# A change to a kernel

A Trainium2 kernel in Tile. Each change is traced through the code before it is run; then its result is given, and at the end why.

## The inputs

From the reference program:

~~~python
D_MODEL = 2048
BATCH = 1
SEQ = 256
DEPTH = 1
HEAD_DIM = 128
MLA_HEADS = D_MODEL // (2 * HEAD_DIM)
MOBA_HEADS = D_MODEL // (2 * HEAD_DIM)
MLA_NOPE = 128
MLA_ROPE = 64
MLA_V = 128
KV_RANK = 512
MOBA_BLOCK = 256
MOBA_TOPK = 3
Q_CHUNK = 128
MOBA_Q_CHUNK = 64
PLE_DIM = 256
ROPE_THETA = 10000.0
EPS = 1e-6
NEG = -1e30
D_FF = -(-8 * D_MODEL // (3 * 256)) * 256
MLA_Q_COLS = MLA_HEADS * (MLA_NOPE + MLA_ROPE)
MOBA_W = MOBA_HEADS * HEAD_DIM
MLA_OUT = MLA_HEADS * MLA_V
MIX_WIDTH = MLA_OUT + MOBA_W
IN_COLS = MLA_Q_COLS + KV_RANK + MLA_ROPE + 3 * MOBA_W
kernel_name = "hybrid_mla_moba_parallel_heads"
_drawn_inputs = setup_inputs
def setup_inputs(seed: int = 0) -> dict:
    key = jax.random.key(seed)
    ks = jax.random.split(key, 20)
    f32 = jnp.float32
    def w(k, shape, fan_in):
        return jax.random.normal(k, shape, f32) * (fan_in ** -0.5)
    def gain(k, shape):
        return 1.0 + 0.02 * jax.random.normal(k, shape, f32)
    x = jax.random.normal(ks[0], (BATCH, SEQ, D_MODEL), f32)
    p = jax.random.normal(ks[1], (DEPTH, BATCH, SEQ, PLE_DIM), f32)
    positions = jnp.broadcast_to(jnp.arange(SEQ, dtype=jnp.int32)[None, :], (BATCH, SEQ))
    return {
        "x": x,
        "p": p,
        "positions": positions,
        "attn_norm": gain(ks[2], (DEPTH, D_MODEL)),
        "w_in": w(ks[3], (DEPTH, D_MODEL, IN_COLS), D_MODEL),
        "kv_norm": gain(ks[4], (DEPTH, KV_RANK)),
        "w_ukv": w(ks[5], (DEPTH, KV_RANK, MLA_HEADS * (MLA_NOPE + MLA_V)), KV_RANK),
        "w_o": w(ks[6], (DEPTH, MIX_WIDTH, D_MODEL), MIX_WIDTH),
        "ffn_norm": gain(ks[7], (DEPTH, D_MODEL)),
        "w_gate": w(ks[8], (DEPTH, D_MODEL, D_FF), D_MODEL),
        "w_up": w(ks[9], (DEPTH, D_MODEL, D_FF), D_MODEL),
        "w_down": w(ks[10], (DEPTH, D_FF, D_MODEL), D_FF),
        "ple_norm": gain(ks[11], (DEPTH, D_MODEL)),
        "w_ple_gate": w(ks[12], (DEPTH, D_MODEL, D_MODEL), D_MODEL),
        "w_ple_proj": w(ks[13], (DEPTH, PLE_DIM, D_MODEL), PLE_DIM),
        "final_norm": gain(ks[14], (D_MODEL,)),
    }
def setup_inputs(seed=0):
    import zlib
    import numpy as np
    out = dict(_drawn_inputs(seed))
    spreads = {}
    factors = {'attn_norm': 8.0, 'kv_norm': 8.0, 'ffn_norm': 4.21, 'ple_norm': 8.0, 'final_norm': 2.786}
    for name, (base, spread) in spreads.items():
        noise = np.random.default_rng([zlib.crc32(name.encode()), seed]).standard_normal(out[name].shape)
        drawn = base * np.exp(spread * noise) if base else spread * noise
        out[name] = __import__('jax').numpy.asarray(drawn.astype(out[name].dtype))
    for name, factor in factors.items():
        out[name] = (out[name] * factor).astype(out[name].dtype)
    return out
~~~

## The kernel

This version passes the check below.

~~~python
from contextlib import ExitStack
import concourse.bass as bass
import concourse.tile as tile
from concourse import mybir
from concourse._compat import with_exitstack
F32 = mybir.dt.float32
F32R = mybir.dt.float32r
BF = mybir.dt.bfloat16
I32 = mybir.dt.int32
AF = mybir.ActivationFunctionType
ALU = mybir.AluOpType
AX = mybir.AxisListType
PSUM = bass.MemoryType.PSUM
SEQ, D = 256, 2048
NT = SEQ // 128
KD = D // 128
HM, HB = 8, 8
NOPE, ROPE, DH = 128, 64, 128
RANK, PLE, DFF = 512, 256, 5632
C_KV = HM * (NOPE + ROPE)
C_PE = C_KV + RANK
C_QB = C_PE + ROPE
C_KB = C_QB + HB * DH
C_VB = C_KB + HB * DH
EPS = 1e-6
NEG = -1e30
MAGIC = 12582912.0
TWO_PI = 6.283185307179586
@with_exitstack
def kernel_body(ctx, tc, x, p, positions, attn_norm, w_in, kv_norm, w_ukv, w_o, ffn_norm,
                             w_gate, w_up, w_down, ple_norm, w_ple_gate, w_ple_proj, final_norm,
                             inv_freq, out):
    nc = tc.nc
    ctx.enter_context(tc.manual_schedule())
    const = ctx.enter_context(tc.tile_pool(name="const", bufs=1))
    wpool = ctx.enter_context(tc.tile_pool(name="wpool", bufs=3))
    big = ctx.enter_context(tc.tile_pool(name="big", bufs=1))
    work = ctx.enter_context(tc.tile_pool(name="work", bufs=2))
    small = ctx.enter_context(tc.tile_pool(name="small", bufs=2))
    psum = ctx.enter_context(tc.tile_pool(name="psum", bufs=1, space=PSUM))
    bank = [psum.tile([128, 512], F32, name=f"bank{i}") for i in range(8)]
    B = {"acc": bank[0:4], "rot": bank[4:8], "next": 0}
    def obank():
        b = B["rot"][B["next"] % len(B["rot"])]
        B["next"] += 1
        return b
    def swap_banks():
        n, rot = B["next"] % len(B["rot"]), B["rot"]
        B["acc"], B["rot"], B["next"] = rot[n:] + rot[:n], B["acc"], 0
    aT = [big.tile([128, KD, SEQ], F32R, name=f"aT{i}") for i in range(2)]
    xt = big.tile([128, NT, D], F32, name="x", tag="xh")
    x_v = x.rearrange("b (t q) d -> q (b t) d", q=128)
    def load_x(dst, c0, c1):
        nc.sync.dma_start(dst[:, :, c0:c1], x_v[:, :, c0:c1])
    jp = const.tile([128, 128], I32, name="jp")
    nc.gpsimd.iota(jp, pattern=[[1, 128]], base=0, channel_multiplier=-1)
    tabs = big.tile([128, 1152], F32, name="tabs", tag="tabs")
    cos, sin = (tabs[:, i:i + 128].rearrange("q (t f) -> q t f", t=NT) for i in (0, 128))
    kpeT, mask, inv, growa, growb = tabs[:, 256:512], tabs[:, 512:896], tabs[:, 896:960], tabs[0:16, 1024:1152], tabs[0:36, 1024:1152]
    nc.sync.dma_start(growa, attn_norm.rearrange("o (k q) -> (o k) q", q=128))
    load_x(xt, 0, 256)
    posi = const.tile([128, NT], I32, name="posi")
    def load_small():
        nc.gpsimd.tensor_copy(inv[:, 0:1], xt[:, 0, 256:257])
        nc.gpsimd.dma_start(inv, bass.AP(tensor=inv_freq.tensor, offset=inv_freq.offset, ap=[[0, 128], [1, 64]]))
        nc.gpsimd.dma_start(posi, positions.rearrange("o (t q) -> q (o t)", q=128))
        for g, r0, n in ((kv_norm, 0, 4), (ffn_norm, 4, 16), (ple_norm, 20, 16)):
            nc.gpsimd.dma_start(growb[r0:r0 + n], g.rearrange("o (k q) -> (o k) q", q=128))
    warm = const.tile([128, 1], F32, name="warm0")
    nc.vector.memset(warm, 0.0)
    nc.scalar.copy(warm, warm)
    ident = const.tile([128, 128], F32, name="ident")
    nc.vector.tensor_scalar(ident, jp, 0.0, None, op0=ALU.is_equal)
    nc.vector.memset(mask[:, 128:256], 0.0)
    nc.vector.tensor_scalar(mask[:, 0:128], jp, 0.0, NEG, op0=ALU.is_gt, op1=ALU.mult)
    nc.vector.tensor_scalar(mask[:, 256:384], jp, 0.0, NEG, op0=ALU.is_gt, op1=ALU.mult)
    gain = const.tile([128, 52], F32, name="gain")
    def gains(rows, c0):
        n = rows.shape[0]
        b = obank()
        nc.tensor.transpose(b[:, 0:n], rows, ident[:n, :n])
        nc.vector.tensor_copy(gain[:, c0:c0 + n], b[:, 0:n])
    zero = work.tile([128, 512], BF, name="junk", tag="junk")
    nc.vector.memset(zero, 0.0)
    def warm_up(n):
        wb = obank()
        for _ in range(n):
            nc.tensor.matmul(wb, zero[:, 0:128], zero, start=True, stop=True)
    warm_up(4)
    gains(growa, 0)
    G_ATT, G_KV, G_FFN, G_PLE = 0, 16, 20, 36
    def split_psum(hi, lo, ps, scale=None):
        if scale is None:
            nc.scalar.copy(hi, ps)
            nc.vector.tensor_tensor(lo, ps, hi.bitcast(F32), op=ALU.subtract)
        else:
            nc.scalar.mul(hi, ps, scale)
            nc.vector.scalar_tensor_tensor(lo, ps, scale, hi.bitcast(F32), op0=ALU.mult, op1=ALU.subtract)
    def act_transpose(src, k0, g0, dst, kd0=None, scaled=False, sums=None):
        kd0 = k0 if kd0 is None else kd0
        part = src[:, :, k0 * 128:k0 * 128 + 256]
        if scaled:
            part = S["nrm"][:, (k0 // 2) % 2]
        b = obank()
        for i in range(2):
            for t in range(NT):
                nc.tensor.transpose(b[:, (2 * i + t) * 128:(2 * i + t + 1) * 128],
                                    part[:, t, i * 128:(i + 1) * 128], ident)
        if sums is None:
            for i in range(2):
                split_psum(dst[0][:, kd0 + i, :], dst[1][:, kd0 + i, :], b[:, i * 256:(i + 1) * 256],
                           gain[:, g0 + k0 + i:g0 + k0 + i + 1])
            return
        whole, some = S["nrm"][:, 2], S["nrm"][:, 3]
        for i in range(2):
            nc.scalar.mul(whole[:, i], b[:, i * 256:(i + 1) * 256], gain[:, g0 + k0 + i:g0 + k0 + i + 1])
        split_psum(dst[0][:, kd0:kd0 + 2, :], dst[1][:, kd0:kd0 + 2, :], whole)
        a11, a21, a12, a22 = (whole[:, i, t * 128:(t + 1) * 128] for i in range(2) for t in range(2))
        some = some.rearrange("q a (b c) -> q (a b) c", b=2)[:, 0:3]
        tt = nc.vector.tensor_tensor
        tt(some[:, 0], a21, a22, op=ALU.add)
        tt(some[:, 1], some[:, 0], a11, op=ALU.subtract)
        tt(some[:, 2], a21, a11, op=ALU.subtract)
        tt(sums[2], a12, some[:, 1], op=ALU.subtract)
        split_psum(sums[0], sums[1], some)
    def square_sum(src, acc):
        junk = work.tile([128, 512], BF, name="junk", tag="junk")
        nc.scalar.activation(junk[:, :src.shape[-1]], src, AF.Square, accum_out=acc)
    def make_rstd(ss, n, name):
        nt = ss.shape[1]
        v = small.tile([128, nt], F32, name="rs_v", tag="rs_v")
        nc.vector.tensor_reduce(v, ss, axis=AX.X, op=ALU.add)
        nc.vector.tensor_scalar(v, v, 1.0 / n, EPS, op0=ALU.mult, op1=ALU.add)
        s = small.tile([128, nt], F32, name="rs_s", tag="rs_s")
        nc.scalar.activation(s, v, AF.Sqrt)
        y = small.tile([128, nt], F32, name="rs_y", tag="rs_y")
        nc.vector.reciprocal(y, s)
        e = small.tile([128, nt], F32, name="rs_e", tag="rs_e")
        nc.vector.tensor_tensor(e, y, y, op=ALU.mult)
        nc.vector.tensor_tensor(e, e, v, op=ALU.mult)
        nc.vector.tensor_scalar(e, e, -0.5, 1.5, op0=ALU.mult, op1=ALU.add)
        r = const.tile([128, nt], F32, name=name)
        nc.vector.tensor_tensor(r, y, e, op=ALU.mult)
        return r
    units = []
    class Unit:
        pass
    def group(name, srcs, ks, chunks, lhs, evac, pool=None, singles=0, per=2, sums=None, sevens=(), adding=(),
              order=None, swap=False, bank0=0, deep=False):
        pairs = [ks[i:i + 1] for i in range(singles)] + [ks[i:i + per] for i in range(singles, len(ks), per)]
        st = {"banks": None, "begun": set()}
        for i, pr in enumerate(pairs):
            u = Unit()
            u.name, u.srcs, u.ks, u.chunks, u.lhs, u.st = name, srcs, pr, chunks, lhs, st
            u.first, u.last, u.evac, u.pool = i == 0, i == len(pairs) - 1, evac, pool
            u.order = order or [(c, t) for c in range(len(chunks)) for t in range(NT)]
            u.idx, u.store, u.again = i, None, None
            u.strassen, u.sevens_first, u.sevens_end = i in sevens, i in sevens[:1], i in sevens[-1:]
            u.mixed, u.sums, u.swap, u.bank0, u.deep, u.adding = len(sevens) > 0, sums, swap, bank0, deep, i in adding
            units.append(u)
    raw = {}
    RING = 12
    raws = [wpool.tile([128, 2048], F32, name=f"raw{i}", tag=f"raw{i}", bufs=1) for i in range(3)]
    ring = [wpool.tile([128, RING * 512], F32R, name=f"ring{p}", tag=f"ring{p}", bufs=1) for p in "hl"]
    more = []
    asking = [-1]
    def load(i):
        if i >= len(units) or units[i].again or i in raw:
            return
        u = units[i]
        u.asked = asking[0]
        n = sum(c1 - c0 for _, c0, c1 in u.srcs)
        nk = len(u.ks)
        if u.raw >= len(raws):
            raws.append(big.tile([128, 2048], F32, name=f"raw{u.raw}", tag=f"f1{'hl'[u.raw - 3]}"))
        r = raws[u.raw][:, 0:nk * n].rearrange("q (k c) -> q k c", k=nk)
        o = 0
        for w, c0, c1 in u.srcs:
            k0 = u.ks[0]
            nc.sync.dma_start(r[:, :, o:o + c1 - c0],
                              w[k0 * 128:(k0 + nk) * 128, c0:c1].rearrange("(k q) c -> q k c", q=128))
            o += c1 - c0
        raw[i] = r
    class Job:
        pass
    jobs, turns = [], []
    def plan(wide):
        last, at = {}, 0
        def job(i, kind, kks, places):
            nonlocal at
            u, jb = units[i], Job()
            jb.unit, jb.kind, jb.kks, jb.turn, jb.first = i, kind, kks, len(turns), None
            if u.store:
                jb.wait = len(turns) - 3
            else:
                top = RING + 4 if u.deep else RING
                while at >= top or (at < RING < at + places) or at + places > top:
                    at = 0 if at + 1 >= top else at + 1
                jb.first = at
                jb.wait = max(last.get(x, -1) for x in range(at, at + places))
                for x in range(at, at + places):
                    last[x] = len(turns)
                at += places
            jobs.append(jb)
            return jb
        order = [0, 1, 2]
        for i, u in enumerate(units):
            u.turns = []
            if u.again:
                continue
            if i == wide + 3:
                order = [3, 4] + order
            u.raw = order.pop(0)
            order.append(u.raw)
            nch, nk = len(u.chunks), len(u.ks)
            if u.strassen:
                todo = [[("11 22", (0,), 2)], [("21", (0,), 1)], [("t3 t1", (0,), 2)], [("t2 t4", (0,), 2)]]
            elif u.store or u.adding or not u.mixed:
                todo = [[("", tuple(range(nk)), nk * nch)]]
            else:
                todo = [[("", (kk,), nch)] for kk in range(nk)]
                if u.last:
                    todo = [[x for y in todo for x in y]]
            for t in todo:
                u.turns.append([job(i, *x) for x in t])
                turns.append(i)
    def parts_of(jb):
        u = units[jb.unit]
        if not hasattr(jb, "h"):
            c = sum(b - a for _, a, b in u.srcs)
            n = {"": c * len(jb.kks), "21": 512}.get(jb.kind, 1024)
            if jb.first is None:
                hl = [x.rearrange("q k c -> q (k c)") for x in parts_tile("wf", u.store, (len(jb.kks), c))]
            elif jb.first >= RING:
                if not more:
                    more.extend(big.tile([128, 2048], F32R, name=f"more{p}", tag=f"f2{p}") for p in "hl")
                o = (jb.first - RING) * 512
                hl = [x[:, o:o + n] for x in more]
            else:
                hl = [x[:, jb.first * 512:jb.first * 512 + n] for x in ring]
            jb.h, jb.l = hl
            for j, kk in enumerate(jb.kks if not jb.kind else ()):
                u.parts = getattr(u, "parts", {})
                u.parts[kk] = [x[:, j * c:j * c + c] for x in hl]
        return jb.h, jb.l
    def raw_of(jb):
        f = raw[jb.unit].rearrange("q k c -> q (k c)")
        c = f.shape[1] // len(units[jb.unit].ks)
        c0, c1 = {"11 22": (512, 1536), "21": (1536, 2048), "t3 t1": (0, 1024), "t2 t4": (1024, 2048),
                  "": (jb.kks[0] * c, (jb.kks[-1] + 1) * c)}[jb.kind]
        return f[:, c0:c1]
    def by_row_tile(n, *aps):
        return [x.rearrange("q (k c) -> q k c", k=n) for x in aps]
    def split_hi(jb, c0=0, c1=None, n=1):
        h, l, r = by_row_tile(n, *parts_of(jb), raw_of(jb))
        if units[jb.unit].adding:
            nc.scalar.mul(l, r, -1.0)
            nc.gpsimd.dma_start(l, r, accum_op=ALU.add)
        nc.scalar.copy(h[:, :, c0:c1], r[:, :, c0:c1])
    def split_lo(jb, c0=0, c1=None, n=1):
        if units[jb.unit].adding:
            return
        h, l, r = by_row_tile(n, *parts_of(jb), raw_of(jb))
        tt = nc.vector.tensor_tensor
        tt(l[:, :, c0:c1], r[:, :, c0:c1], h[:, :, c0:c1].bitcast(F32), op=ALU.subtract)
        if jb.kind in ("11 22", "21"):
            f = raw[jb.unit].rearrange("q k c -> q (k c)")
            b12, b11, b22, b21 = (f[:, 512 * j:512 * j + 512] for j in range(4))
            if jb.kind == "11 22":
                tt(b11, b12, b11, op=ALU.subtract)
                tt(b12, b12, b22, op=ALU.subtract)
                tt(b22, b22, b11, op=ALU.subtract)
            else:
                tt(b21, b21, b22, op=ALU.subtract)
    def split(jb):
        split_hi(jb)
        split_lo(jb)
    def three(b, xs, h, l, start, stop):
        xh, xl = xs
        nc.tensor.matmul(b, xh, h, start=start, stop=False)
        nc.tensor.matmul(b, xl, h, start=False, stop=False)
        nc.tensor.matmul(b, xh, l, start=False, stop=stop)
    def take_banks(u):
        banks = u.st["banks"] = u.st["banks"] or {}
        for j, ct in enumerate(u.order):
            if ct not in banks:
                banks[ct] = B["acc"][(j + u.bank0) % 4] if u.pool is None else obank()
    def begins(u, key):
        new = key not in u.st["begun"]
        u.st["begun"].add(key)
        return new
    def product(u, kks):
        end = u.last and kks[-1] == len(u.ks) - 1
        take_banks(u)
        parts = u.parts if not u.again else units[u.again].parts
        for c, t in u.order:
            c0, c1 = u.chunks[c]
            b = u.st["banks"][c, t][:, 0:c1 - c0]
            for kk in kks:
                h, l = parts[kk]
                three(b, u.lhs(u.ks[kk], t), h[:, c0:c1], l[:, c0:c1], begins(u, (c, t)), end and kk == kks[-1])
            if end:
                if u.mixed:
                    us = S["U"][:, t, c0:c1]
                    nc.vector.tensor_tensor(us, us, b, op=ALU.add)
                    u.evac(c, t, c0, c1, us)
                else:
                    u.evac(c, t, c0, c1, b)
        if end and u.mixed:
            B["acc"], B["rot"], B["next"] = u.st["free"], [u.st["banks"][ct] for ct in u.order], 0
        elif end and u.swap:
            swap_banks()
    def seven(u, turn):
        st = u.st
        if turn == 0 and u.sevens_first:
            take_banks(u)
            n = B["next"] % 4
            st["free"] = B["rot"][n:] + B["rot"][:n]
            B["rot"], B["next"] = [st["banks"][0, 1]] if u.first else [], 0
            st.update(zip(("m1", "m7", "m5", "m6"), st["free"]))
        h, l = u.turns[turn][0].h, u.turns[turn][0].l
        k = u.ks[0]
        a11, a12, a22 = u.lhs(k, 0), u.lhs(k + 1, 0), u.lhs(k + 1, 1)
        s1, s2, s3, s4 = (u.sums(k, j) for j in range(4))
        todo = ((("m1", a11), ("m3", s4)), (("m2", a12),), (("m7", s3), ("m5", s1)), (("m6", s2), ("m4", a22)))[turn]
        alone = {"m2": (1, 0), "m3": (0, 0), "m4": (1, 1)}
        for q, (m, xs) in enumerate(todo):
            b = st["banks"][alone[m]] if m in alone else st[m]
            three(b, xs, h[:, 512 * q:512 * q + 512], l[:, 512 * q:512 * q + 512], begins(u, alone.get(m, m)),
                  u.sevens_end and m not in alone)
        if turn == 3 and u.sevens_end:
            U = S["U"] = big.tile([128, NT, 1024], F32, name="U", tag="vb")
            c2, c1 = U[:, :, 0:512], U[:, :, 512:1024]
            tt = nc.vector.tensor_tensor
            nc.scalar.copy(c1[:, 0], st["m1"])
            tt(c2[:, 0], c1[:, 0], st["m6"], op=ALU.add)
            tt(c1[:, 1], c2[:, 0], st["m7"], op=ALU.add)
            tt(c2[:, 0], c2[:, 0], st["m5"], op=ALU.add)
            tt(c2[:, 1], c1[:, 1], st["m5"], op=ALU.add)
            B["rot"], B["next"] = st["free"], 0
    tasks, posts = [], []
    def add(gen, wait=0, front=False):
        tasks.insert(0 if front else len(tasks), [wait, gen])
    def step():
        for tk in list(tasks):
            if tk[0] > 0:
                tk[0] -= 1
                continue
            try:
                d = next(tk[1])
                tk[0] = (d or 1) - 1
            except StopIteration:
                tasks.remove(tk)
    def lhs_of(tiles):
        return lambda k, t: (tiles[0][:, k, t * 128:(t + 1) * 128], tiles[1][:, k, t * 128:(t + 1) * 128])
    def rotary_tables():
        pos = const.tile([128, NT], F32, name="pos")
        nc.gpsimd.tensor_copy(pos, posi)
        scr = work.tile([128, 4, NT, 64], F32, name="ra", tag="ra", bufs=1)
        ang, n, nh, pr = (scr[:, i] for i in range(4))
        eng = nc.gpsimd
        for t in range(NT):
            eng.tensor_scalar(ang[:, t], inv, pos[:, t:t + 1], None, op0=ALU.mult)
        eng.tensor_scalar(n, ang, 1.0 / TWO_PI, MAGIC, op0=ALU.mult, op1=ALU.add)
        eng.tensor_scalar(n, n, MAGIC, None, op0=ALU.subtract)
        eng.tensor_scalar(nh, n, 1.0 / 2048.0, MAGIC, op0=ALU.mult, op1=ALU.add)
        eng.tensor_scalar(nh, nh, MAGIC, 2048.0, op0=ALU.subtract, op1=ALU.mult)
        eng.tensor_tensor(n, n, nh, op=ALU.subtract)
        import numpy as np
        rest, parts = TWO_PI, []
        for _ in range(3):
            c = float(np.floor(rest / 2.0 ** (np.floor(np.log2(rest)) - 10)) * 2.0 ** (np.floor(np.log2(rest)) - 10))
            parts.append(c)
            rest -= c
        parts.append(float(np.float32(rest)))
        for c in parts:
            for m in (nh, n):
                eng.tensor_scalar(pr, m, -c, None, op0=ALU.mult)
                eng.tensor_tensor(ang, ang, pr, op=ALU.add)
        yield 3
        PI = 3.1415925
        nc.vector.tensor_scalar(ang, ang, PI, -PI, op0=ALU.min, op1=ALU.max)
        nc.vector.tensor_scalar(pr, ang, -1.0, None, op0=ALU.mult)
        nc.vector.tensor_tensor(pr, pr, ang, op=ALU.max)
        nc.vector.tensor_scalar(pr, pr, -1.0, TWO_PI / 4.0, op0=ALU.mult, op1=ALU.add)
        nc.scalar.activation(sin, ang, AF.Sin)
        nc.scalar.activation(cos, pr, AF.Sin)
    def rope(x1, x2, cs, sn, shape, o1=None, o2=None):
        n = 1
        for s in shape[1:]:
            n *= s
        names = "abc"[:len(shape) - 1]
        pat = f"q ({' '.join(names)}) -> q {' '.join(names)}"
        kw = {m: s for m, s in zip(names, shape[1:])}
        a = work.tile([128, 512], F32, name="ra", tag="ra", bufs=1)
        b = rb_tile
        a, b = a[:, :n].rearrange(pat, **kw), b[:, :n].rearrange(pat, **kw)
        o1 = x1 if o1 is None else o1
        o2 = x2 if o2 is None else o2
        tt = nc.vector.tensor_tensor
        tt(a, x1, sn, op=ALU.mult)
        tt(b, x2, sn, op=ALU.mult)
        tt(o1, x1, cs, op=ALU.mult)
        tt(o1, o1, b, op=ALU.subtract)
        tt(o2, x2, cs, op=ALU.mult)
        tt(o2, o2, a, op=ALU.add)
    att = big.tile([128, 3072], F32, name="att", tag="att")
    turn = {"P": 0, "pT": 0}
    rb_tile, kp_tile = att[:, 2304:2816], att[:, 2816:3072]
    def attention_tile(kind):
        n = turn[kind]
        turn[kind] += 1
        o = (n % 4) * 384 if kind == "P" else 1536 + (n % 2) * 384
        return att[:, o:o + 384]
    def scores(scale, qT, kT, qpe, pT):
        s = obank()
        for q, c0, nk in ((0, 0, 128), (1, 128, 256)):
            nc.tensor.matmul(s[:, c0:c0 + nk], qT[:, q * 128:(q + 1) * 128], kT[:, 0:nk],
                             start=True, stop=qpe is None)
            if qpe is not None:
                nc.tensor.matmul(s[:, c0:c0 + nk], qpe[:, q * 128:(q + 1) * 128], kpeT[:, 0:nk],
                                 start=False, stop=True)
        P = attention_tile("P")
        nc.vector.scalar_tensor_tensor(P, s[:, 0:384], scale, mask, op0=ALU.mult, op1=ALU.add)
        nm = small.tile([128, 2], F32, name="nm", tag="nm")
        sm = small.tile([128, 2], F32, name="sm", tag="sm")
        cols = ((0, 128), (128, 384))
        for q, (c0, c1) in enumerate(cols):
            nc.vector.tensor_reduce(nm[:, q:q + 1], P[:, c0:c1], axis=AX.X, op=ALU.max, negate=True)
        for q, (c0, c1) in enumerate(cols):
            nc.scalar.activation(P[:, c0:c1], P[:, c0:c1], AF.Exp, bias=nm[:, q:q + 1],
                                 accum_out=sm[:, q:q + 1])
        yield 1
        ri = small.tile([128, 2], F32, name="ri", tag="ri")
        nc.vector.reciprocal(ri, sm)
        for q, (c0, c1) in enumerate(cols):
            nc.scalar.mul(P[:, c0:c1], P[:, c0:c1], ri[:, q:q + 1])
        yield 2
        b = obank()
        for i in range(3):
            nc.tensor.transpose(b[:, i * 128:(i + 1) * 128], P[:, i * 128:(i + 1) * 128], ident)
        nc.scalar.copy(pT(), b[:, 0:384])
    def values(v, pT, oT):
        o = obank()
        nc.tensor.matmul(o[:, 0:256], v(0), pT[:, 0:256], start=True, stop=False)
        nc.tensor.matmul(o[:, 128:256], v(1), pT[:, 256:384], start=False, stop=True)
        split_psum(oT[0], oT[1], o[:, 0:256])
    def head_mla(half, i):
        hh = 4 * half + i
        st = S["kv", half]
        t = []
        def alloc():
            t.append(attention_tile("pT"))
            return t[0]
        yield from scores((NOPE + ROPE) ** -0.5, S["qk"][0][:, hh], S["qk"][1][:, hh],
                          S["qpT"][:, half, i], alloc)
        yield 1
        values(lambda kt: st[:, kt, i * 256 + 128:i * 256 + 256], t[0],
               (S["oM"][0][:, hh, :], S["oM"][1][:, hh, :]))
        S["done"] += 1
    def head_moba(hh):
        def alloc():
            if "pTb" not in S:
                S["pTb"] = big.tile([128, 8, 384], F32, name="pTb", tag="xh")
            return S["pTb"][:, hh]
        yield from scores(DH ** -0.5, S["qk"][0][:, hh], S["qk"][1][:, hh], None, alloc)
        yield 1
        S["doneB"] += 1
    S = {"done": 0, "doneB": 0}
    ssx = const.tile([128, NT, 4], F32, name="ssx")
    ssc = const.tile([128, NT, 1], F32, name="ssc")
    def x_stats(j):
        for t in range(NT):
            square_sum(xt[:, t, j * 512:(j + 1) * 512], ssx[:, t, j:j + 1])
    def prologue():
        for k in range(2, KD, 2):
            if k == 2:
                add(rotary_tables(), 1)
            if k == 8:
                gains(growb, 16)
            if k in (6, 8, 12, 14):
                x_stats({6: 0, 8: 1, 12: 2, 14: 3}[k])
            if k == 14:
                def rx():
                    S["rx"] = make_rstd(ssx, D, "rx")
                posts.append(rx)
            act_transpose(xt, k, G_ATT, aT)
            yield
    def stage_tile(n):
        return big.tile([128, NT, n], F32, name="stage", tag="stage")
    def cs_b(tab, t, nh, half):
        src = tab[:, t, ::(64 // half)] if half != 64 else tab[:, t, :]
        return src[:, None, :].to_broadcast([128, nh, half])
    def after_ga():
        def g():
            st = S["ga"]
            S["qpT"] = big.tile([128, 2, 4, SEQ], F32, name="qpT", tag="f1l")
            ckt = big.tile([128, 2, 4, SEQ], F32R, name="ckvT", tag="f1h")
            ck = [ckt[:, 0], ckt[:, 1]]
            S["ckvT"] = ck
            for t in range(NT):
                square_sum(st[:, t, 0:512], ssc[:, t, 0:1])
            kp = kp_tile.rearrange("q (t a b) -> q t a b", t=NT, a=2)
            pe = st[:, :, 512:576]
            for i in range(2):
                rope(pe[:, :, 0:32], pe[:, :, 32:64], cos[:, :, ::2], sin[:, :, ::2], [128, NT, 32],
                     kp[:, :, i, 0:32], kp[:, :, i, 32:64])
            yield 1
            S["rc"] = make_rstd(ssc, RANK, "rc")
            act_transpose(st, 0, G_KV, ck)
            act_transpose(st, 2, G_KV, ck)
            yield 1
            b = obank()
            for t in range(NT):
                nc.tensor.transpose(b[:, t * 128:(t + 1) * 128], kp[:, t].rearrange("q a b -> q (a b)"), ident)
            nc.scalar.copy(kpeT, b[:, 0:256])
        add(g())
    def transpose_heads(src, col, n, dst):
        for i0 in range(0, n, 2):
            b = obank()
            for i in range(2):
                for t in range(NT):
                    nc.tensor.transpose(b[:, (2 * i + t) * 128:(2 * i + t + 1) * 128],
                                        src[:, t, col(i0 + i):col(i0 + i) + 128], ident)
            nc.scalar.copy(dst[:, i0:i0 + 2, :], b.rearrange("q (a s) -> q a s", a=2))
            yield 1
    def qk_tile():
        if "qk" not in S:
            S["qk"] = [big.tile([128, 8, SEQ], F32, name=f"qk{i}", tag=f"f2{'hl'[i]}") for i in range(2)]
        return S["qk"]
    def after_q_mla(half):
        def g():
            st = S["q"]
            qk = qk_tile()
            qpT = S["qpT"][:, half]
            qp = qpT[:, 0:2].rearrange("q i s -> q (i s)").rearrange("q (t h r) -> q t h r", t=NT, h=4)
            s4 = st.rearrange("q t (h r) -> q t h r", h=4)
            for t in range(NT):
                rope(s4[:, t, :, 128:160], s4[:, t, :, 160:192], cs_b(cos, t, 4, 32), cs_b(sin, t, 4, 32),
                     [128, 4, 32], qp[:, t, :, 0:32], qp[:, t, :, 32:64])
            yield 1
            yield from transpose_heads(st, lambda i: i * 192, 4, qk[0][:, 4 * half:4 * half + 4])
            b = obank()
            for j in range(2):
                for t in range(NT):
                    nc.tensor.transpose(b[:, (2 * j + t) * 128:(2 * j + t + 1) * 128],
                                        qp[:, t, 2 * j:2 * j + 2, :].rearrange("q a b -> q (a b)"), ident)
            for i in range(2):
                nc.gpsimd.memset(qpT[64 - 64 * i:128 - 64 * i, i::2], 0.0)
                nc.scalar.copy(qpT[64 * i:64 * i + 64, i::2], b[64 * i:64 * i + 64].rearrange("q (h s) -> q h s", h=2))
        add(g())
    def after_kv(half):
        def g():
            st = S["kv", half]
            qk = S["qk"]
            yield 1
            yield from transpose_heads(st, lambda i: i * 256, 4, qk[1][:, 4 * half:4 * half + 4])
            yield 1
            for i in range(4):
                add(head_mla(half, i), 0, True)
                yield 1
        add(g())
    def after_qk_moba(half):
        def g():
            st = S["qkb"]
            qk = S["qk"]
            s8 = st.rearrange("q t (h r) -> q t h r", r=128)
            for h0 in (0, 4):
                for t in range(NT):
                    sh = s8[:, t, h0:h0 + 4]
                    rope(sh[:, :, 0:64], sh[:, :, 64:128], cs_b(cos, t, 4, 64), cs_b(sin, t, 4, 64), [128, 4, 64])
                    yield 1
            yield 1
            while S["done"] < 4 + 4 * half:
                yield 1
            q = transpose_heads(st, lambda i: i * 128, 4, qk[0][:, 4 * half:4 * half + 4])
            k = transpose_heads(st, lambda i: 512 + i * 128, 4, qk[1][:, 4 * half:4 * half + 4])
            for _ in zip(q, k):
                yield 1
            while S["done"] < 8:
                yield 1
            for i in range(4):
                add(head_moba(4 * half + i), 0, True)
                if half == 0 or i != 1:
                    yield 1
        add(g())
    def parts_tile(name, slot, shape=(8, SEQ)):
        return [big.tile([128, *shape], F32R, name=name + s, tag=f"{slot}{s}") for s in "hl"]
    def after_v_moba():
        def g():
            S["oB"] = parts_tile("oB", "f1")
            v = S["vb"]
            for hh in range(8):
                while S["doneB"] <= hh:
                    yield 1
                values(lambda kt: v[:, kt, hh * 128:(hh + 1) * 128], S["pTb"][:, hh],
                       (S["oB"][0][:, hh, :], S["oB"][1][:, hh, :]))
                if hh % 2 == 1:
                    yield 1
            S["h"] = big.tile([128, NT, D], F32, name="h", tag="xh")
            for j in range(4):
                load_x(S["h"], j * 512, j * 512 + 512)
        add(g(), 1)
    def simple_evac(key, alloc, rstd, after, nb=4):
        left = {"n": nb}
        def f(c, t, c0, c1, b):
            if left["n"] == nb:
                S[key] = alloc()
            nc.scalar.mul(S[key][:, t, c0:c1], b, S[rstd][:, t:t + 1])
            left["n"] -= 1
            if left["n"] == 0:
                after()
        return f
    wi, wu, wo = w_in[0], w_ukv[0], w_o[0]
    K16 = list(range(KD))
    C2 = [(0, 512), (512, 1024)]
    a_l = lhs_of(aT)
    def kv_alloc(half):
        if "uv" not in S:
            S["uv"] = big.tile([128, 2, NT, 1024], F32, name="uv", tag="xh")
        return S["uv"][:, half]
    def oM_alloc():
        S["oM"] = parts_tile("oM", "f0")
    oM_alloc()
    def ck_l(k, t):
        return lhs_of(S["ckvT"])(k, t)
    def ga_evac(c, t, c0, c1, b):
        if "ga" not in S:
            S["ga"] = stage_tile(576)
            S["vb"] = big.tile([128, NT, 1024], F32, name="vb", tag="vb")
        r = S["rx"][:, t:t + 1]
        if c == 0:
            nc.scalar.mul(S["ga"][:, t, 0:512], b, r)
        else:
            nc.scalar.mul(S["ga"][:, t, 512:576], b[:, 0:64], r)
            nc.scalar.mul(S["vb"][:, t, 0:384], b[:, 64:448], r)
            if t == 1:
                after_ga()
    group("ga", [(wi, C_KV, C_QB), (wi, C_VB, C_VB + 384)], K16, [(0, 512), (512, 960)], a_l, ga_evac, singles=2)
    group("q0", [(wi, 0, 768)], K16, [(0, 384), (384, 768)], a_l,
          simple_evac("q", lambda: stage_tile(768), "rx", lambda: after_q_mla(0)))
    group("u0", [(wu, 0, 1024)], [0, 1, 2, 3], C2, ck_l,
          simple_evac(("kv", 0), lambda: kv_alloc(0), "rc", lambda: after_kv(0)))
    group("q1", [(wi, 768, 1536)], K16, [(0, 384), (384, 768)], a_l,
          simple_evac("q", lambda: stage_tile(768), "rx", lambda: after_q_mla(1)))
    group("u1", [(wu, 1024, 2048)], [0, 1, 2, 3], C2, ck_l,
          simple_evac(("kv", 1), lambda: kv_alloc(1), "rc", lambda: after_kv(1)))
    group("qk0", [(wi, C_QB, C_QB + 512), (wi, C_KB, C_KB + 512)], K16, C2, a_l,
          simple_evac("qkb", lambda: stage_tile(1024), "rx", lambda: after_qk_moba(0)))
    group("qk1", [(wi, C_QB + 512, C_KB), (wi, C_KB + 512, C_VB)], K16, C2, a_l,
          simple_evac("qkb", lambda: stage_tile(1024), "rx", lambda: after_qk_moba(1)))
    def v_evac(c, t, c0, c1, b):
        nc.scalar.mul(S["vb"][:, t, 384 + c0:384 + c1], b, S["rx"][:, t:t + 1])
        if (c, t) == (1, 1):
            after_v_moba()
    group("v", [(wi, C_VB + 384, C_VB + 1024)], K16, [(0, 320), (320, 640)], a_l, v_evac)
    def o_l(k, t):
        tl = S["oM"] if k < 8 else S["oB"]
        return lhs_of(tl)(k % 8, t)
    ssh = const.tile([128, NT, 4], F32, name="ssh")
    ssp = const.tile([128, NT, 4], F32, name="ssp")
    ssf = const.tile([128, NT, 5], F32, name="ssf")
    def add_evac(col0, ss, after):
        left = {"n": 4}
        def f(c, t, c0, c1, b):
            h = S["h"]
            hs = h[:, t, col0 + c0:col0 + c1]
            nc.vector.tensor_tensor(hs, hs, b, op=ALU.add)
            if ss is not None:
                q = (col0 + c0) // 512
                square_sum(hs, ss[:, t, q:q + 1])
            left["n"] -= 1
            if left["n"] == 0 and after is not None:
                after()
        return f
    def norm_half(k0, g0, ss=None, name=None):
        def after():
            def g():
                for k in range(k0, k0 + 8, 2):
                    act_transpose(S["h"], k, g0, aT)
                    if k == k0 and ss is not None:
                        S[name] = make_rstd(ss, D, name)
                    if k % 4 == 2:
                        yield 1
            add(g(), 1)
        return after
    SEVENS = 4
    def ffn_norm_half(k0):
        def after():
            def g():
                if k0 == 0:
                    S["nrm"] = stage_tile(1024).rearrange("q t (a b) -> q (t a) b", a=2).rearrange(
                        "q n (u v) -> q n u v", u=2)
                    S["sums"] = big.tile([128, 2, 4, 3, 128], F32R, name="sums", tag="att")
                    if SEVENS > 4:
                        S["sums4"] = big.tile([128, 2, SEVENS - 4, 3, 128], F32R, name="sums4", tag="tabs")
                    S["s4"] = big.tile([128, SEVENS, 128], F32, name="s4", tag="vb")
                    S["rs"] = make_rstd(ssh[:, :, 0:2], D // 2, "rs")
                    yield 1
                def scale(k):
                    for t in range(NT):
                        nc.scalar.mul(S["nrm"][:, (k // 2) % 2, t], S["h"][:, t, k * 128:k * 128 + 256], S["rs"][:, t:t + 1])
                scale(k0)
                if k0:
                    scale(k0 + 2)
                yield 1
                for k in range(k0, k0 + 8, 2):
                    sums = [*(sums_of(k, i) for i in range(2)), S["s4"][:, k // 2]] if k // 2 < SEVENS else None
                    act_transpose(S["h"], k, G_FFN, aT, scaled=True, sums=sums)
                    nx = k + (4 if k0 else 2)
                    if nx < k0 + 8:
                        scale(nx)
                    if k == 8:
                        rf = make_rstd(ssh, D, "rf0")
                        S["rf"] = const.tile([128, NT], F32, name="rf")
                        nc.vector.reciprocal(S["rf"], S["rs"])
                        nc.vector.tensor_tensor(S["rf"], S["rf"], rf, op=ALU.mult)
                    yield 1
            add(g(), 1 if k0 == 0 else 0)
        return after
    def sums_of(k, i):
        return S["sums"][:, i, k // 2] if k < 8 else S["sums4"][:, i, k // 2 - 4]
    def a_sums(k, j):
        if j == 3:
            return tuple(aT[i][:, k, 128:256] for i in range(2))
        return tuple(sums_of(k, i)[:, j] for i in range(2))
    def fourth_sums():
        split_psum(*(aT[i][:, 0:2 * SEVENS:2, 128:256] for i in range(2)), S["s4"])
    group("wo0", [(wo, 0, 1024)], K16, C2, o_l, add_evac(0, ssh, ffn_norm_half(0)))
    group("wo1", [(wo, 1024, 2048)], K16, C2, o_l, add_evac(1024, ssh, ffn_norm_half(8)), swap=True, deep=True)
    ffT = {}
    def gate_evac(c, t, c0, c1, b):
        if "ff" not in S:
            S["ff"] = stage_tile(1024)
        nc.scalar.activation(S["ff"][:, t, c0:c1], b, AF.Silu, scale=S["rf"][:, t:t + 1])
        if "s4" in S and (c, t) == (1, 1):
            fourth_sums()
            S.pop("s4")
    def up_evac(ci, n, nb):
        left = {"n": nb}
        def f(c, t, c0, c1, b, off=0):
            st = S["ff"][:, t, c0 - off:c1 - off]
            nc.vector.scalar_tensor_tensor(st, b, S["rf"][:, t:t + 1], st, op0=ALU.mult, op1=ALU.mult)
            left["n"] -= 1
            if left["n"] == 0:
                turned = ff_transpose(ci, n, S.pop("ff"))
                if 0 < ci < 5:
                    S["turned"] = turned
                else:
                    add(turned, 1)
        return f
    def ff_transpose(ci, n, st):
        if ci == 5:
            ft = big.tile([128, 2, 6, SEQ], F32R, name="ffT", tag="att")
            tl = ffT[ci] = [ft[:, 0], ft[:, 1]]
        else:
            tl = ffT[ci] = parts_tile("ffT", "f0")
        for k in range(0, n // 128, 2):
            b = obank()
            for i in range(2):
                for t in range(NT):
                    nc.tensor.transpose(b[:, (2 * i + t) * 128:(2 * i + t + 1) * 128],
                                        st[:, t, (k + i) * 128:(k + i + 1) * 128], ident)
            split_psum(tl[0][:, k:k + 2, :], tl[1][:, k:k + 2, :], b.rearrange("q (a s) -> q a s", a=2))
            if k % 4 == 2:
                yield 1
    def ff_l(k, t):
        ci, kk = divmod(k, 8)
        return lhs_of(ffT[ci])(kk, t)
    wg, wup, wd = w_gate[0], w_up[0], w_down[0]
    def mixed(name, order=((1, 0), (0, 0), (1, 1), (0, 1))):
        pairs = {'g0': '0 1 2 3 4 5 6 7'}.get(name, '4 5 S0 S1 S2 S3 6 7').split()
        n = [int(x.strip("S+")) for x in pairs]
        sevens = tuple(i for i, x in enumerate(pairs) if x[0] == "S")
        return dict(ks=[2 * x + i for x in n for i in range(2)], chunks=C2, lhs=a_l, sums=a_sums, sevens=sevens,
                    adding=tuple(i for i, x in enumerate(pairs) if x[-1] == "+"), order=list(order) if sevens else None,
                    swap=not sevens, deep=True)
    def gate(ci):
        group(f"g{ci}", [(wg, ci * 1024, ci * 1024 + 1024)], evac=gate_evac, **mixed(f"g{ci}"))
    def up(ci):
        group(f"u{ci}", [(wup, ci * 1024, ci * 1024 + 1024)], evac=up_evac(ci, 1024, 4), **mixed(f"u{ci}"))
    def gate_up(ci):
        c0 = ci * 1024
        ue = up_evac(ci, 512, 2)
        def both(c, t, a0, a1, b):
            if c == 0:
                gate_evac(c, t, a0, a1, b)
            else:
                ue(c, t, a0, a1, b, 512)
        group(f"gu{ci}", [(wg, c0, DFF), (wup, c0, DFF)], evac=both,
              **mixed(f"gu{ci}", order=((0, 0), (1, 0), (0, 1), (1, 1))))
    def down(k0, k1, name, ss=None, after=(None, None), halves=(0, 1)):
        for hc in halves:
            group(f"{name}{hc}", [(wd, hc * 1024, hc * 1024 + 1024)], list(range(k0, k1)), C2, ff_l,
                  add_evac(hc * 1024, ss, after[hc]), swap=True, deep=True)
    for ci in range(5):
        gate(ci)
        if ci:
            down(8 * ci - 8, 8 * ci, f"d{ci}", halves=(0,))
        up(ci)
        if ci:
            down(8 * ci - 8, 8 * ci, f"d{ci}", after=(None, lambda: add(S.pop("turned"), 0)), halves=(1,))
    gate_up(5)
    down(32, 44, "dl", ssp, [norm_half(8 * hc, G_PLE, ssp if hc else None, "rp") for hc in range(2)])
    def p_l(k, t):
        return lhs_of([ffT[5][0][:, 4:6], ffT[5][1][:, 4:6]])(k, t)
    p_v = p[0, 0].rearrange("(t q) e -> q t e", q=128)
    def p_load():
        st = work.tile([128, NT, PLE], F32, name="ra", tag="ra", bufs=1)
        nc.sync.dma_start(st, p_v)
        fg = big.tile([128, D], F32, name="fg", tag="vb")
        S["fg"] = fg
        nc.sync.dma_start(fg, bass.AP(tensor=final_norm.tensor, offset=final_norm.offset, ap=[[0, 128], [1, D]]))
        yield 3
        b = obank()
        for i in range(2):
            for t in range(NT):
                nc.tensor.transpose(b[:, (2 * i + t) * 128:(2 * i + t + 1) * 128],
                                    st[:, t, i * 128:(i + 1) * 128], ident)
        split_psum(ffT[5][0][:, 4:6], ffT[5][1][:, 4:6], b.rearrange("q (a s) -> q a s", a=2))
    wpg, wpp = w_ple_gate[0], w_ple_proj[0]
    PE_B = {}
    def pe_evac(hc):
        def f(c, t, c0, c1, b):
            for o in range(0, 1024, 512):
                if c0 == o:
                    PE_B[hc * 1024 + c0, t] = b
        return f
    def pg_bank(b, t, col, n, off=0):
        st = S["sg"][:, t, col % 1024:col % 1024 + n]
        hs = S["h"][:, t, col:col + n]
        nc.scalar.activation(st, b[:, off:off + n], AF.Sigmoid, scale=S["rp"][:, t:t + 1])
        nc.vector.tensor_tensor(st, st, PE_B[col // 512 * 512, t][:, off:off + n], op=ALU.mult)
        nc.vector.tensor_tensor(hs, hs, st, op=ALU.add)
    def h_stats(t, col, n, i):
        square_sum(S["h"][:, t, col:col + n], ssf[:, t, i:i + 1])
    def times_gain(t, col):
        hs = S["h"][:, t, col:col + 512]
        nc.vector.tensor_tensor(hs, hs, S["fg"][:, col:col + 512], op=ALU.mult)
    def pg_evac(base):
        def f(c, t, c0, c1, b):
            if "sg" not in S:
                S["sg"] = stage_tile(1024)
            col = base + c0
            pg_bank(b, t, col, 512)
            def later():
                h_stats(t, col, 512, col // 512)
                yield 2
                times_gain(t, col)
            add(later(), 1)
            if base == 0 and (c, t) == (1, 1):
                S.pop("sg")
        return f
    def pg_last(c, t, c0, c1, b):
        h, col = S["h"], 1536
        v0 = small.tile([128, 1], F32, name="v0", tag="v0")
        nc.vector.tensor_reduce(v0, ssf[:, t, 0:3], axis=AX.X, op=ALU.add)
        nc.vector.tensor_scalar(v0, v0, 1.0 / D, EPS, op0=ALU.mult, op1=ALU.add)
        for i in range(2):
            pg_bank(b, t, col + 256 * i, 256, 256 * i)
        warm = small.tile([128, 1], F32, name="warm", tag="warm")
        nc.scalar.activation(warm, S["rp"][:, 0:1], AF.Sqrt)
        for i in range(2):
            h_stats(t, col + 256 * i, 256, 3 + i)
        last = S["sg"][:, t, 512:1024]
        nc.vector.tensor_tensor(last, h[:, t, col:D], S["fg"][:, col:D], op=ALU.mult)
        v1 = small.tile([128, 1], F32, name="v1", tag="v1")
        nc.vector.scalar_tensor_tensor(v1, ssf[:, t, 3:4], 1.0 / D, v0, op0=ALU.mult, op1=ALU.add)
        v = small.tile([128, 1], F32, name="v", tag="v")
        nc.vector.scalar_tensor_tensor(v, ssf[:, t, 4:5], 1.0 / D, v1, op0=ALU.mult, op1=ALU.add)
        s = small.tile([128, 1], F32, name="s", tag="s")
        nc.scalar.activation(s, v, AF.Sqrt)
        y = small.tile([128, 1], F32, name="y", tag="y")
        nc.vector.reciprocal(y, s)
        e = small.tile([128, 1], F32, name="e", tag="e")
        nc.vector.scalar_tensor_tensor(e, y, v, y, op0=ALU.mult, op1=ALU.mult)
        nc.vector.tensor_scalar(e, e, -0.5, 1.5, op0=ALU.mult, op1=ALU.add)
        nc.vector.tensor_scalar(h[:, t, 0:512], h[:, t, 0:512], y, e, op0=ALU.mult, op1=ALU.mult)
        nc.sync.dma_start(out_v[:, t, 0:512], h[:, t, 0:512])
        r = small.tile([128, 1], F32, name="r", tag="r")
        nc.vector.tensor_tensor(r, y, e, op=ALU.mult)
        nc.scalar.mul(h[:, t, 512:1024], h[:, t, 512:1024], r)
        nc.scalar.dma_start(out_v[:, t, 512:1024], h[:, t, 512:1024])
        nc.vector.tensor_scalar(h[:, t, 1024:1536], h[:, t, 1024:1536], y, e, op0=ALU.mult, op1=ALU.mult)
        nc.sync.dma_start(out_v[:, t, 1024:1536], h[:, t, 1024:1536])
        nc.vector.tensor_scalar(last, last, y, e, op0=ALU.mult, op1=ALU.mult)
        nc.sync.dma_start(out_v[:, t, 1536:2048], last)
    out_v = out.rearrange("b (t q) d -> q (b t) d", q=128)
    for base, n in ((0, 1024), (1024, 512)):
        group(f"pg{base}", [(wpg, base, base + n)], K16, C2[:n // 512], a_l, pg_evac(base), per=2048 // n)
        units_pe = len(units) - (3 if base else 4)
        group(f"pe{base}", [(wpp, base, base + 1024)], [0, 1], C2, p_l, pe_evac(base // 1024), pool="o")
        units.insert(units_pe, units.pop())
    n0 = len(units)
    group("pgf", [(wpg, 1536, 2048)], K16, [(0, 512)], a_l, pg_last, per=4, bank0=2)
    for t in range(NT):
        for i in range(4):
            if t:
                u = Unit()
                u.__dict__.update(units[n0 + i].__dict__)
                u.again = n0 + i
                units.append(u)
            units[n0 + 4 * t + i].order = [(0, t)]
            units[n0 + 4 * t + i].store = (None, "f2", None, "f0")[i] if not t else None
            units[n0 + 4 * t + i].bank0 = 2 + t
    wide = next(i for i, u in enumerate(units) if u.name == "g0")
    plan(wide)
    load(0)
    load(1)
    load_x(xt, 256, 512)
    load(2)
    load_small()
    load_x(xt, 512, 768)
    first = []
    for k in range(2):
        b = obank()
        first.append(b)
        for t in range(NT):
            nc.tensor.transpose(b[:, t * 128:(t + 1) * 128], xt[:, t, k * 128:(k + 1) * 128], ident)
    warm_up(4)
    split_psum(aT[0][:, 0, :], aT[1][:, 0, :], first[0][:, 0:256], gain[:, 0:1])
    split_hi(jobs[0], 0, 512)
    split_lo(jobs[0], 0, 512)
    split_psum(aT[0][:, 1, :], aT[1][:, 1, :], first[1][:, 0:256], gain[:, 1:2])
    split_hi(jobs[0], 512, 960)
    split_lo(jobs[0], 512, 960)
    split(jobs[1])
    add(prologue(), 1)
    nxt, j = 2, 0
    for i, u in enumerate(units):
        asking[0] = i
        load(i + 3)
        if i < 5:
            load_x(xt, 768 + 256 * i, 1024 + 256 * i)
        if u.name == "dl0" and u.idx == 2:
            add(p_load())
        for n in range(max(1, len(u.turns))):
            todo = []
            while nxt < len(jobs) and jobs[nxt].wait < j and jobs[nxt].unit <= i + 3 and \
                    (jobs[nxt].unit <= i + 2 or i >= wide and units[jobs[nxt].unit].asked < i):
                todo.append(jobs[nxt])
                nxt += 1
            summed = [jb for jb in todo if jb.kind in ("t3 t1", "t2 t4") and
                      any(x.unit == jb.unit and x.kind in ("11 22", "21") for x in todo)]
            ahead = [jb for jb in todo if jb not in summed] if i >= 5 else []
            for jb in ahead:
                split_hi(jb)
            if n % 2 == 0:
                step()
            for jb in todo:
                if i < 3:
                    for c0, c1 in units[jb.unit].chunks:
                        split_hi(jb, c0, c1, len(jb.kks))
                        split_lo(jb, c0, c1, len(jb.kks))
                    continue
                if jb not in ahead:
                    split_hi(jb)
                split_lo(jb)
            while posts:
                posts.pop()()
            done = jobs[nxt].unit - 1 if nxt < len(jobs) else len(units)
            for m in range(i + 4, min(done + 6, len(units)) if i >= wide else min(done + 4, wide + 3)):
                load(m)
            if u.strassen:
                seven(u, n)
            else:
                product(u, [kk for jb in u.turns[n] for kk in jb.kks] if u.turns else range(len(u.ks)))
            j += not u.again
_INS = ["x", "p", "positions", "attn_norm", "w_in", "kv_norm", "w_ukv", "w_o", "ffn_norm", "w_gate", "w_up",
        "w_down", "ple_norm", "w_ple_gate", "w_ple_proj", "final_norm"]
def kernel(**inputs):
    import numpy as np
    import concourse.bacc as bacc
    from concourse.bass_utils import run_bass_kernel_spmd
    nc = bacc.Bacc("TRN2", target_bir_lowering=False, num_devices=1)
    arrays, args = {}, []
    for name in _INS:
        a = np.ascontiguousarray(inputs[name])
        arrays[f"in_{name}"] = a
        args.append(nc.dram_tensor(f"in_{name}", a.shape, mybir.dt.from_np(a.dtype), kind="ExternalInput").ap())
    inv = (10000.0 ** (-(np.arange(64, dtype=np.float64) * 2.0 / 128.0))).astype(np.float32).reshape(1, 64)
    arrays["in_inv_freq"] = inv
    args.append(nc.dram_tensor("in_inv_freq", inv.shape, mybir.dt.from_np(inv.dtype), kind="ExternalInput").ap())
    o = nc.dram_tensor("out_h", (1, SEQ, D), F32, kind="ExternalOutput").ap()
    with tile.TileContext(nc) as tc:
        kernel_body(tc, *args, o)
    r = run_bass_kernel_spmd(nc, [arrays], core_ids=[0])
    return r.results[0]["out_h"]
~~~

## The check

Each version is built for the chip and then run in the instruction-level simulator with its race detector on. The run must end, and the outputs must be finite and agree with the reference within bounds. A version can fail by a data race, a semaphore race, a deadlock, NaN or inf, wrong values, a read of memory that it has not written, or a refusal by the build. The simulator fills memory that was never written with NaN and refuses most reads of bytes that still belong to an earlier tile. Tile gives a tile its slot at its first write; tiles of one tag take their slots in the order in which the code first writes them, while other ready work may be reordered; a deadlock over slots is found when the kernel is built.

## Change 1, to the kernel above

~~~diff
--- before.py
+++ after.py
@@ -193,8 +193,8 @@
             if u.store:
                 jb.wait = len(turns) - 3
             else:
-                top = RING + 4 if u.deep else RING
-                while at >= top or (at < RING < at + places) or at + places > top:
+                top = RING + 6 if i >= wide + 3 else RING + 4 if u.deep else RING
+                while at >= top or at + places > top or any(at < x < at + places for x in (RING, RING + 4)):
                     at = 0 if at + 1 >= top else at + 1
                 jb.first = at
                 jb.wait = max(last.get(x, -1) for x in range(at, at + places))
@@ -209,7 +209,7 @@
             if u.again:
                 continue
             if i == wide + 3:
-                order = [3, 4] + order
+                order = [3] + order
             u.raw = order.pop(0)
             order.append(u.raw)
             nch, nk = len(u.chunks), len(u.ks)
@@ -235,7 +235,13 @@
                 if not more:
                     more.extend(big.tile([128, 2048], F32R, name=f"more{p}", tag=f"f2{p}") for p in "hl")
                 o = (jb.first - RING) * 512
-                hl = [x[:, o:o + n] for x in more]
+                if o >= 2048:
+                    if len(more) == 2:
+                        most = big.tile([128, 2, 1024], F32R, name="most", tag="f1l")
+                        more.extend(most[:, x] for x in range(2))
+                    hl = [x[:, o - 2048:o - 2048 + n] for x in more[2:]]
+                else:
+                    hl = [x[:, o:o + n] for x in more[:2]]
             else:
                 hl = [x[:, jb.first * 512:jb.first * 512 + n] for x in ring]
             jb.h, jb.l = hl
@@ -684,7 +690,7 @@
                         yield 1
             add(g(), 1)
         return after
-    SEVENS = 4
+    SEVENS = 5
     def ffn_norm_half(k0):
         def after():
             def g():
@@ -769,7 +775,7 @@
         return lhs_of(ffT[ci])(kk, t)
     wg, wup, wd = w_gate[0], w_up[0], w_down[0]
     def mixed(name, order=((1, 0), (0, 0), (1, 1), (0, 1))):
-        pairs = {'g0': '0 1 2 3 4 5 6 7'}.get(name, '4 5 S0 S1 S2 S3 6 7').split()
+        pairs = {'g0': '0 1 2 3 4 5 6 7'}.get(name, '5 6 S0 S1 S2 S3 S4 7').split()
         n = [int(x.strip("S+")) for x in pairs]
         sevens = tuple(i for i, x in enumerate(pairs) if x[0] == "S")
         return dict(ks=[2 * x + i for x in n for i in range(2)], chunks=C2, lhs=a_l, sums=a_sums, sevens=sevens,
~~~

### Trace

1. The hunks, in order.
- `plan.job`: `top` becomes 18 for every unit with `i >= wide + 3`, whether `u.deep` or not. Jobs may not straddle place 12 or place 16.
- `plan`: `order = [3] + order`, so four raw buffers instead of five. Raw 4 (tag `f1l`) goes away.
- `parts_of`: places 16 and 17 go to a new tile `most` [128, 2, 1024], tag `f1l`. Places 12 to 15 stay in `more`, tags `f2h` and `f2l`.
- `SEVENS = 5`: alters `sums4` (tag `tabs`), `s4` (tag `vb`) and the slice in `fourth_sums`.
- `mixed`: the pair list becomes `5 6 S0 S1 S2 S3 S4 7`.

2. SEVENS: are the fifth sums written before they are read? `sums4` is 2·1·3·128·4 = 3072 B in a slot of 1152·4 = 4608 B. `s4` is 2560 B in an 8192 B slot. `sums_of(8, i)` gives `S["sums4"][:, i, 0]`, and `ffn_norm_half(8)` fills it in the trip with k = 8, as well as `S["s4"][:, 4]`. `fourth_sums` then writes `aT[i][:, 0:10:2, 128:256]`, which is k = 0, 2, 4, 6, 8, five blocks for five. It runs at the last evacuation of g0, after every plain product of g0. Later gate and up groups use plain rows 10 to 15 only, so an overwritten block is never read there as plain data. The last readers of `tabs` (`mask` and `kpeT` in `scores`) are traced before wo0. This closes.

3. Does a task ask for a bank while `B["rot"]` is empty in the Strassen stretch, now 20 turns long? Two plain units still come first, each with a `step()` at n = 0, and the `step()` of S0's turn 0 comes before `seven` empties the list. `ff_transpose` needs at most a wait and two runs, so it has issued its last `obank()` by then. The longer stretch adds no task. Closed by the place of `step()`.

4. `most`: who holds `f1l` earlier? `qpT`, then the low half of `oB`. `oB` is last read in wo1, before `wide`. Places 16 and 17 belong only to units from wide+3 on, and those are split at wide+1 at the earliest, because wide+3 is first asked for at i = wide. `most` is 8192 B, as `qpT` was. Width: a two-place job has n = 1024 and offset 0; a one-place job ("21", n = 512) fits at 0 or 512. Closed.

5. Raw buffers: are loads still far enough behind splits? From wide+3 the order holds four entries, so unit m reuses the buffer of unit m-4. The load loop is unchanged: `min(done + 6, len(units))`, so m reaches done+5, and `done = jobs[nxt].unit - 1`. Unit done+5 shares its buffer with unit done+1, which still has at least one unsplit job, `jobs[nxt]`. With five buffers it shared with `done`, whose splits were all traced. Now the DMA of unit done+5 is traced before the remaining `split_hi`/`split_lo` of unit done+1. Those splits read `raw[...]`, a view of the same tile, and take the later unit's weights. The start `i + 4` does not prevent it: the current unit is split before its product, so done is at least i-1 and done+5 at least i+4. Nothing in `load` guards against it. The order is tracked, so this is no race: it gives finite wrong weights, if the kernel gets as far as running.

6. The first hunk drops `u.deep` for late units. Which units can now land in `more`? pg0, pe0, pg1024, pe1024 and pgf are not deep and had top 12. Now they may take places 12 to 15. Yet pgf's unit 1 has `store` "f2": `parts_tile("wf", "f2", ...)` is a new tile with tags `f2h` and `f2l`, the very slots of `more` (`bufs=1`). Does a pgf job after it use `more`? The places must be run by hand.

7. Places up to gu5. ga to wo0 make 60 four-place steps in a ring of 12 (ga's two singles count as one), so `at` = 12. wo1, with top 16, takes 12, 0, 4, 8 twice and leaves 12. g0 takes the same and leaves 12. A mixed group has sizes 2,2,2,2, five times (2,1,2,2), then 2,2.
- u0 from 12: plain at 12, 14, 16, 0; S0 at 2, 4, 5, 7; S1 at 9, 11, 12, 14; S2 at 16, 0, 1, 3; S3 at 5, 7, 8, 10; S4 at 12, 14, 16 (15 would straddle), 0; tail at 2, 4. It leaves 6.
- g1 from 6 leaves 2; d1's first half takes 2, 6, 12, 0 and leaves 4.
- u1 from 4 leaves 16; the second half of d1 takes 0, 4, 8, 12 and leaves 16.
- From 16 a mixed group leaves 14, and four jobs of four then take 0, 4, 8, 12 and leave 16. This repeats through u4 and d4. gu5 leaves 14.

8. Places from dl on. All jobs have four places. Starting at 14, the first would straddle 16, and 16 + 4 exceeds 18, so it goes to 0. The cycle is then 0, 4, 8, 12. dl has 12 jobs, ending the cycle exactly. pg0 has 8, pe0 1, pg1024 4 (four rows of 512 columns each), pe1024 1: 14 jobs, numbers 0 to 13. pgf unit 0 is number 14, place 8. Unit 1 is stored and takes no place. Unit 2 is number 15, place 12, so `jb.first >= RING` and it lives in `more`.

9. What follows from that? `jobs` are consumed in order by `nxt`, so pgf unit 1 is split first: `nc.scalar.copy(h..., r...)` is the first write of `wf`, and it needs the slots of `more`. `more` is released only when all its accessors have finished. Those include pgf unit 2's `nc.scalar.copy` into `more`, which comes later in the code on the same engine, and the matmuls that read it. ScalarE's queue is strict FIFO, as the Trainium skill's PSUM page states, and `tc.manual_schedule()` is in force. The copy into `wf` therefore waits for a release that needs a copy behind it. In the version before, unit 2 had top 12 and never touched `more`. This cycle over slots is met while the kernel is built.

10. Does an earlier `more` access give the same trouble, or something earlier refuse? New operands are SBUF copies and subtractions of legal shapes, and nothing grows beyond existing slots. No earlier refusal appears.

11. Two faults remain. The raw-buffer reuse in step 5 would give wrong values in a run, but the slot cycle between `wf` and `more` on `f2h`/`f2l` is found at build, before any value exists. The forecast is a deadlock, with wrong values the alternative should the build somehow get through.

Verdict before the run: it deadlocks (chance of passing: 3 in 100).

### Result

The version deadlocked.

~~~text
DeadlockException: Deadlock detected!
Tile wfh_7749 (needed by I-7751, InstTensorCopy from kernel.py::265) is waiting for a slot of tag 'f2h' of pool 'big' (bufs=1); all of that tag's slots are held by moreh_2499.
If the tiles on a line above must be live at the same time, raise bufs= for their tag or give some of them another tag.
  line 991, in kernel: with tile.TileContext(nc) as tc:
~~~

## Trying a fix

Step 9 found it: `wfh_7749`, needed by I-7751 at `kernel.py::265`, waits for the one `f2h` slot held by `moreh_2499`. The `top` line admits units that are not deep; they must stay below `RING`. Step 5's load limit, left over from five raw buffers, is mended too.

~~~diff
--- before.py
+++ after.py
@@ -194,5 +194,5 @@
                 jb.wait = len(turns) - 3
             else:
-                top = RING + 6 if i >= wide + 3 else RING + 4 if u.deep else RING
+                top = (RING + 6 if i >= wide + 3 else RING + 4) if u.deep else RING
                 while at >= top or at + places > top or any(at < x < at + places for x in (RING, RING + 4)):
                     at = 0 if at + 1 >= top else at + 1
@@ -966,5 +966,5 @@
                 posts.pop()()
             done = jobs[nxt].unit - 1 if nxt < len(jobs) else len(units)
-            for m in range(i + 4, min(done + 6, len(units)) if i >= wide else min(done + 4, wide + 3)):
+            for m in range(i + 4, min(done + 5, len(units)) if i >= wide else min(done + 4, wide + 3)):
                 load(m)
             if u.strassen:
~~~

After `dl1` every job stays in places 0 to 11, so the last accessors of `more` are traced well before `wf` is written. Loads now reach at most unit `done + 4`, whose buffer was last used by unit `done`, already split. `most` and the fifth sums fit their slots. What remains is a hidden slot or ordering fault, or the bounds on the values with five Strassen pairs; a pass is likely. Chance of passing: 87 in 100.

The patched version passed the check.

The run confirms that the slot cycle is gone and, not being a run on a chip, nothing beyond the check. The patch removes the cycle and keeps places 16 and 17 for deep units from `wide + 3` on. It gives up places 12 to 15 for the late units that are not deep; their jobs take four places each and never fit at 16. The `done + 5` hunk, sound by the code, was not run alone. "they must stay below `RING`" is too strong: only a use of `more` after the first write of `wf` closes the cycle.

## Why change 1 failed

The rule comes from the code and the message: with `bufs=1`, a tag's next tile gets its slot after the last use of the tile that holds it, so under `tc.manual_schedule()` no such use on the engine of the new tile's first write may come later in the code than that write. Before the change `top` was `RING` for units that are not deep, so the last use of `more` lay in `dl`, ahead of `wf`.

Step 5's fault has its own rule: with four raw buffers a load may be traced only once the unit four before it is fully split.

On a chip. The build stops while the instructions are being ordered, so no program exists and nothing reaches a chip.

The trace in hindsight. The forecast was right. Steps 6 to 9 decided it, and their place counts hold when recounted. One side claim in step 2 is false: the readers of `tabs` "are traced before wo0". In `after_qk_moba(1)` the four rope yields, the further `yield 1` and the two transpose trips fill the first seven of `v`'s eight steps. Head 4 is added in the eighth, so `scores` for heads 4 to 7 is traced in `wo0`, at its first step or later. The step's conclusion still stands, because `sums4` is first written in `ffn_norm_half(8)`.

Step 5's second fault, unit done+5 overwriting the raw buffer of unit done+1, was never seen in a run: the failing version stopped in the build, and the patched version limits the loads to done+4. The kernel before the change lacks it, since its `order = [3, 4] + order` gives five buffers.

To carry over. When a change lets more units use a buffer whose tag is later handed to another tile, run the placement by hand to the last unit. Check that no use of the old tile follows the first write of the new one.
